# A change to a kernel

A Trainium2 kernel in raw Bass. Each change is traced through the code before it is run; then its result is given, and at the end why.

## The inputs

From the reference program:

~~~python
D_MODEL = 1024
BATCH = 1
SEQ = 512
DEPTH = 1
D_MIX = D_MODEL
ATT_WIDTH = D_MIX // 2
HGRN_WIDTH = D_MIX - ATT_WIDTH
ATT_HEADS = 4
ATT_VDIM = ATT_WIDTH // ATT_HEADS
ATT_QKDIM = ATT_VDIM // 2
HGRN_HEADS = 4
HGRN_VDIM = HGRN_WIDTH // HGRN_HEADS
HGRN_EXPAND = 128
HGRN_FDIM = HGRN_HEADS * HGRN_EXPAND
N_GROUPS = 4
EXPERTS_PER_GROUP = 8
TOP_K = 2
D_EXPERT = 512
ROPE_THETA = 10000.0
NORM_EPS = 1e-6
SUBLN_EPS = 1e-5
Q_BLOCK = 128
CHUNK = 64
IN_COLS = 3 * ATT_WIDTH + 3 * HGRN_FDIM + 2 * HGRN_WIDTH
kernel_name = 'hymba_diffattn_hgrn2_hmoe_encoder'
_drawn_inputs = setup_inputs
def setup_inputs(seed: int = 0) -> dict:
    key = jax.random.key(seed)
    ks = jax.random.split(key, 20)
    f32 = jnp.float32
    nrm = lambda k, shp, s: jax.random.normal(k, shp, f32) * s
    L, D, G, E, F = DEPTH, D_MODEL, N_GROUPS, EXPERTS_PER_GROUP, D_EXPERT
    return {
        'x': nrm(ks[0], (BATCH, SEQ, D), 1.0),
        'w_in': nrm(ks[1], (L, D, IN_COLS), D ** -0.5),
        'w_out': nrm(ks[2], (L, D_MIX, D), D_MIX ** -0.5),
        'g_mix': 1.0 + nrm(ks[3], (L, D), 0.02),
        'lam_params': nrm(ks[4], (L, 4, ATT_QKDIM), 0.1),
        'subln_g': 1.0 + nrm(ks[5], (L, ATT_VDIM), 0.02),
        'hgrn_gnorm_g': 1.0 + nrm(ks[6], (L, HGRN_VDIM), 0.02),
        'hgrn_lb': nrm(ks[7], (2, L + 1, HGRN_FDIM), 0.1),
        'g_ffn': 1.0 + nrm(ks[8], (L, D), 0.02),
        'w_gr': nrm(ks[9], (L, D, G), D ** -0.5),
        'b_gr': nrm(ks[10], (L, G), 0.01),
        'w_er': nrm(ks[11], (L, G, D, E), D ** -0.5),
        'b_er': nrm(ks[12], (L, G, E), 0.01),
        'w_gate': nrm(ks[13], (L, G, E, D, F), D ** -0.5),
        'w_up': nrm(ks[14], (L, G, E, D, F), D ** -0.5),
        'w_down': nrm(ks[15], (L, G, E, F, D), F ** -0.5),
        'g_final': 1.0 + nrm(ks[16], (D,), 0.02),
    }
def setup_inputs(seed=0):
    import zlib
    import numpy as np
    out = dict(_drawn_inputs(seed))
    spreads = {}
    factors = {'lam_params': 91.472,
     'subln_g': 8.564,
     'hgrn_gnorm_g': 12.247,
     'hgrn_lb': 6.718,
     'b_gr': 24.059,
     'b_er': 19.931,
     'g_final': 23.401,
     'g_ffn': 5.352}
    for name, (base, spread) in spreads.items():
        noise = np.random.default_rng([zlib.crc32(name.encode()), seed]).standard_normal(out[name].shape)
        drawn = base * np.exp(spread * noise) if base else spread * noise
        out[name] = __import__('jax').numpy.asarray(drawn.astype(out[name].dtype))
    for name, factor in factors.items():
        out[name] = (out[name] * factor).astype(out[name].dtype)
    return out
~~~

## The kernel

This version passes the check below. Parts that the changes do not touch are left out, as marked.

~~~python
from contextlib import ExitStack
import concourse.bass as bass
import numpy as np
from concourse import mybir
ALU = mybir.AluOpType
ACT = mybir.ActivationFunctionType
F32 = mybir.dt.float32
I32 = mybir.dt.int32
X = mybir.AxisListType.X
P = 128
T = 512
D = 1024
NT = T // P
NK = D // P
H = 4
HD = 128
QD = 64
SLICES = 8
NG, NE, NX = 4, 8, 32
F = 512
# ... lines 21 to 30 left out
def small_constants():
# ... lines 32 to 36 left out
    named = {
        "ident": np.eye(P),
# ... lines 39 to 43 left out
        "key4": every(np.arange(NG, 0, -1)),
# ... lines 45 to 51 left out
    at, n = {}, 0
    for name, a in named.items():
        at[name] = (n, a.shape[1])
        n += a.shape[1]
    return np.concatenate([np.asarray(a, np.float32) for a in named.values()], 1), at
# ... lines 57 to 70 left out
def slot_rows():
    token = np.arange(T).reshape(NT, P).T
    rows = np.zeros((P, NT, 2, 4), np.int32)
    rows[..., 0] = token[:, :, None]
    rows[..., 1] = 2 * token[:, :, None] + np.arange(2)
# ... lines 76 to 86 stand in the diff
    scratch_t = nc.dram_tensor("slot_table", [TABW * CAP, 4], I32, kind="Internal").ap()
    scratch_y = nc.dram_tensor("pair_rows", [2 * T, D], F32, kind="Internal").ap()
    w_in = a["w_in"][0].rearrange("(k p) (s h c) -> k p s h c", p=P, s=SLICES, h=H)
    w_out = a["w_out"][0].rearrange("(k p) n -> p k n", p=P)
    w_gate = a["w_gate"][0].rearrange("g e (p k) f -> (g e) p (k f)", p=P)
    w_up = a["w_up"][0].rearrange("g e (p k) f -> (g e) p (k f)", p=P)
    w_down = a["w_down"][0].rearrange("g e (p k) d -> (g e) p (k d)", p=P)
    x_tiles = a["x"][0].rearrange("(j p) d -> p j d", p=P)
    out_tiles = out[0].rearrange("(j p) d -> p j d", p=P)
    ctx = ExitStack()
    with ctx:
        KB = 1024
        base = (nc.sbuf_base + 31) // 32 * 32
        end = nc.sbuf_usable_end - base
        def region(start, stop):
            cursor = [start]
            def place(name, shape, dt=F32):
                size = 4 * int(np.prod(shape))
                at = cursor[0]
                cursor[0] += (size + 31) // 32 * 32
                assert cursor[0] <= stop, (name, cursor[0], stop)
                return nc.alloc_sbuf_tensor_at(name, [P, *shape], dt, offset=base + at)
            return place
        x_sb = region(0, 16 * KB)("x_sb", [NT, D])
        mixer_x = region(0, 16 * KB)
        decay = mixer_x("decay", [2, 8, P])
        ke = mixer_x("ke", [2, 7, P])
        hT = region(16 * KB, 32 * KB)("hT", [NK, T])
        WE = 3 * NK * F
        ring_at = region(32 * KB, 128 * KB)
        ring = [ring_at(f"ring{p}", [WE]) for p in range(2)]
        front0 = region(32 * KB, 80 * KB)
# ... lines 119 to 125 left out
        kend = front0("kend", [2, P])
        state = front0("state", [P])
        front1 = region(80 * KB, 128 * KB)
        w_sb = front1("w_sb", [NK * SLICES * P])
        qk = front1("qk", [NT, 2 * HD])
# ... lines 131 to 136 stand in the diff
        g_ffn = keep("g_ffn_sb", [D])
        g_fin = keep("g_fin_sb", [D])
        cols = keep("cols", [NK + 2])
        lam = keep("lam", [8])
        stat = keep("stat", [64])
        br = keep("br", [NG + NX])
# ... lines 143 to 150 left out
        shared = 128 * KB + sum(
            (4 * n + 31) // 32 * 32 for n in
            (sum(n for _, n in const_at.values()), D, D, NK + 2, 8, 64, NG + NX, TABW * 4, NT * 8, NT * 2,
             MAXB - NX + 1, 2, 2, 2, 8))
        front2 = region(shared, end)
        catT = front2("catT", [2 * H, T])
        qe = front2("qe", [3, 8, P])
        x2_pad = front2("x2_pad", [KB])
        lb1 = x2_pad[:, :].rearrange("p (d n) -> p d n", d=2)
        sg = front2("sg", [NT, 4, P])
        lb = front2("lb", [2, H * HD])
# ... lines 162 to 164 left out
        square = front2("square", [D])
# ... lines 166 to 170 left out
        route_at = region(shared + 32 * KB, end)
        x2 = region(shared + 16 * KB, shared + 32 * KB)("x2", [NT, D])
        moe = region(shared, shared + 32 * KB)
        xg = [moe(f"xg{p}", [D]) for p in range(2)]
        xT = [moe(f"xT{p}", [NK, CAP]) for p in range(2)]
# ... lines 176 to 178 left out
        ysb = [moe(f"ysb{p}", [D]) for p in range(2)]
        wr = region(shared, shared + 16 * KB)
        logit = route_at("logit", [NT, NG + NX])
# ... lines 182 to 189 left out
        ps = ctx.enter_context(nc.psum_tensor("ps", [P, 8, 512], F32))
# ... lines 191 to 193 left out
        ident, before, ones = cc("ident"), cc("before"), cc("ones")
        router = wr("router", [NK, NG + NX])
        def sem(name):
            return ctx.enter_context(nc.semaphore(name))
        const_in = sem("const_in")
        x_in = sem("x_in")
        x_again = sem("x_again")
        tables_in = sem("tables_in")
        w_landed = [sem(f"w_landed{n}") for n in range(2)]
        wout_in = sem("wout_in")
        router_in = sem("router_in")
        table_clear = sem("table_clear")
        rows_out = sem("rows_out")
        slots_out = sem("slots_out")
        tab_in = sem("tab_in")
        gate_in = [sem(f"gate_in{p}") for p in range(2)]
        up_in = [sem(f"up_in{p}") for p in range(2)]
        down_in = [sem(f"down_in{p}") for p in range(2)]
        gathered = [sem(f"gathered{p}") for p in range(2)]
# ... lines 213 to 218 left out
        x_rstd = sem("x_rstd")
# ... lines 220 to 224 left out
        p0_left = sem("p0_left")
        p1_left = sem("p1_left")
        roped = sem("roped")
        gated = sem("gated")
        logged = sem("logged")
        taken = sem("taken")
        turned_ps = sem("turned_ps")
# ... lines 232 to 237 left out
        att_pv = sem("att_pv")
# ... lines 239 to 248 left out
        chunk_ps = sem("chunk_ps")
        chunk_o = sem("chunk_o")
        chunk_s = sem("chunk_s")
        head_sq = sem("head_sq")
        head_rstd = sem("head_rstd")
        head_norm = sem("head_norm")
# ... lines 255 to 260 stand in the diff
        f_normed = sem("f_normed")
        f_turned = sem("f_turned")
        f_turned_sb = sem("f_turned_sb")
        logits_ps = sem("logits_ps")
        route = sem("route")
        route_exp = sem("route_exp")
        ranked = sem("ranked")
        routed = sem("routed")
        idx_ready = sem("idx_ready")
        sidx_ready = sem("sidx_ready")
# ... lines 271 to 275 left out
        hid_done = sem("hid_done")
# ... lines 277 to 286 left out
        block = ctx.enter_context(nc.Block())
        N_CONST = 10
        STEPS = 8
        chunk_of = lambda i: i if i < NT else 2 * NT - 1 - i
        s_before = lambda i: i - (i > NT - 1)
# ... lines 292 to 297 stand in the diff
            for j in range(NT):
                sp.dma_start(x_sb[:, j, :], x_tiles[:, j, :]).then_inc(x_in, 16)
            sp.dma_start(cst[:, :], a["c_small"]).then_inc(const_in, 16)
            sp.dma_start(cols[:, 0:NK], a["g_mix"][0].rearrange("(k p) -> p k", p=P),
                         allow_slow_non_contiguous=True).then_inc(const_in, 16)
            sp.dma_start(cols[:, NK:NK + 1], a["subln_g"][0].rearrange("(p o) -> p o", o=1),
                         allow_slow_non_contiguous=True).then_inc(const_in, 16)
            sp.dma_start(cols[:, NK + 1:NK + 2], a["hgrn_gnorm_g"][0].rearrange("(p o) -> p o", o=1),
                         allow_slow_non_contiguous=True).then_inc(const_in, 16)
            def load_head(h, n):
                for k in range(NK):
                    at = (2 * k + n) * 4 * P
                    sp.dma_start(w_sb[:, at:at + 4 * P].rearrange("p (s c) -> p s c", s=4),
# ... lines 311 to 314 left out
            for d in range(2):
                for r, to in ((0, lb[:, d, :]), (1, lb1[:, d, :])):
                    sp.dma_start(to, a["hgrn_lb"][d, r:r + 1, :].to_broadcast([P, H * HD])).then_inc(const_in, 16)
            sp.dma_start(br[:, 0:NG], a["b_gr"].to_broadcast([P, NG])).then_inc(const_in, 16)
# ... lines 319 to 321 left out
            sp.dma_start(br[:, NG:], a["b_er"].rearrange("l g e -> l (g e)").to_broadcast([P, NX])).then_inc(tables_in, 16)
            sp.dma_start(g_ffn[:, :], a["g_ffn"].to_broadcast([P, D])).then_inc(tables_in, 16)
            sp.dma_start(g_fin[:, :], a["g_final"].rearrange("(o n) -> o n", o=1).to_broadcast([P, D])).then_inc(tables_in, 16)
            sp.dma_start(rows[:, :, :, :].rearrange("p a b c -> p (a b c)"), a["c_rows"]).then_inc(tables_in, 16)
            sp.dma_start(scratch_t, a["c_empty"]).then_inc(table_clear, 16)
            with sp.Fori(1, H) as h:
                for n in range(2):
# ... lines 329 to 339 stand in the diff
            def load_down(p, e):
                sp.dma_start(ring[p][:, 2 * NK * F:], w_down[e]).then_inc(down_in[p], 16)
            load_in(0, 0)
            load_down(0, 0)
            sp.wait_ge(mixed, 2 * NT)
            sp.dma_start(router[:, :, 0:NG], a["w_gr"][0].rearrange("(k p) g -> p k g", p=P)).then_inc(router_in, 16)
            for g in range(NG):
                sp.dma_start(router[:, :, NG + g * NE:NG + (g + 1) * NE],
                             a["w_er"][0, g].rearrange("(k p) e -> p k e", p=P)).then_inc(router_in, 16)
            load_in(1, 1)
            load_down(1, 1)
            for j in range(NT):
                sp.wait_ge(f_normed, j + 1)
                sp.dma_start(scratch_h[j * P:(j + 1) * P, :], x2[:, j, :]).then_inc(rows_out, 16)
            sp.wait_ge(slots_out, 2 * NT * 16)
            by_slot = scratch_t.rearrange("(b s) w -> s b w", s=CAP)
            for half in range(2):
                sp.dma_start(tab[half * CAP:(half + 1) * CAP, :, :], by_slot).then_inc(tab_in, 16)
# ... lines 358 to 365 left out
            sp.wait_ge(routed, 1)
# ... lines 367 to 376 left out
            for j in range(NT):
                sp.wait_ge(l_out, j + 1)
                sp.dma_start(out_tiles[:, j, :], x_sb[:, j, :]).then_inc(stored, 16)
            sp.wait_ge(stored, NT * 16)
        @block.gpsimd
        def _(pool):
            def rsqrt(dst, src):
                return pool.tensor_tensor(dst, src, cc("power")[:, 0:dst.shape[-1]], ALU.pow)
            pool.wait_ge(const_in, N_CONST * 16)
            pool.wait_ge(x_sq, NT)
            pool.tensor_scalar(stat[:, 4:8], stat[:, 0:4], 1.0 / D, 1e-6, ALU.mult, ALU.add).then_inc(x_rstd, 1)
# ... lines 388 to 401 stand in the diff
                    kT = turned[:, 3 + d, c * P:(c + 1) * P]
                    pool.wait_ge(decayed, h * STEPS + i + 1)
                    if i >= 2:
                        pool.wait_ge(pairs_ps, h * STEPS + i - 1)
                        pool.wait_ge(kend_ps, h * STEPS + i - 1)
                    pool.tensor_tensor(ke[:, b, :, :], decay[:, b, 1:8, :], kT.unsqueeze(1).to_broadcast([P, 7, P]),
# ... lines 408 to 417 stand in the diff
                pool.tensor_scalar(stat[:, 40 + j:41 + j], stat[:, 36 + j:37 + j], 1.0 / D, 1e-6, ALU.mult, ALU.add).then_inc(f_rstd, 1)
                pool.wait_ge(f_rstd, 2 * j + 1)
                rsqrt(stat[:, 44 + j:45 + j], stat[:, 40 + j:41 + j]).then_inc(f_rstd, 1)
            pool.wait_ge(table_clear, 16)
            pool.wait_ge(routed, 1)
            for j in range(NT):
                for c in range(2):
                    pool.indirect_dma_start(scratch_t, bass.IndirectOffsetOnAxis(ap=pos[:, j, c:c + 1], axis=0),
                                            rows[:, j, c, :], None).then_inc(slots_out, 16)
            pool.wait_ge(tab_in, 32)
# ... lines 428 to 434 stand in the diff
                b = 2 * t + p
                pool.wait_ge(xT_ps, b + 1)
                gather(b + PREF, p)
# ... lines 438 to 444 stand in the diff
                                        ysb[p][0:CAP, :], None, bounds_check=2 * T - 1,
                                        oob_is_err=False).then_inc(scattered[p], 16)
            gather(0, 0)
            gather(1, 1)
            for p in range(2):
# ... lines 450 to 462 left out
            for j in range(NT):
                pool.wait_ge(l_sq, j + 1)
                pool.tensor_scalar(stat[:, 52 + j:53 + j], stat[:, 48 + j:49 + j], 1.0 / D, 1e-6, ALU.mult, ALU.add).then_inc(l_rstd, 1)
                pool.wait_ge(l_rstd, 2 * j + 1)
                rsqrt(stat[:, 56 + j:57 + j], stat[:, 52 + j:53 + j]).then_inc(l_rstd, 1)
        R = {}
        @block.vector
        def _(dve):
# ... lines 471 to 480 left out
            dve.tensor_reduce(lam[:, 0:2], square[:, 256:384].rearrange("p (a c) -> p a c", a=2), X, ALU.add).then_inc(prep, 1)
            dve.tensor_tensor(lb[:, :, :].rearrange("p a b -> p (a b)"), x2_pad[:, :],
                              lb[:, :, :].rearrange("p a b -> p (a b)"), ALU.subtract).then_inc(prep, 1)
            dve.wait_ge(lb_exp, 2)
            dve.tensor_scalar(lb[:, :, :], lb[:, :, :], 1.0, None, ALU.add).then_inc(prep, 1)
# ... lines 486 to 489 left out
            dve.tensor_scalar(lam[:, 4:5], lam[:, 5:6], -LAMBDA_INIT, None, ALU.add).then_inc(prep, 1)
            dve.tensor_scalar(cols[:, NK:NK + 1], cols[:, NK:NK + 1], 1.0 - LAMBDA_INIT, None, ALU.mult).then_inc(prep, 1)
            dve.wait_ge(prep, 8)
            dve.wait_ge(tables_in, 8 * 16)
            def leave_piece(g, q):
                n, j = q // NT, q % NT
                if n == 0:
# ... lines 497 to 502 left out
                    dve.wait_ge(p0_left, g * 2 * NT + 2 * (j + 1))
                    if not isinstance(g, int) and j == 0:
                        dve.wait_ge(turned_ps, g * 5 - 3)
# ... lines 506 to 512 left out
                    dve.tensor_tensor(xo, xo, turn[:, :, :], ALU.add).then_inc(roped, 1)
# ... lines 514 to 516 left out
                dve.wait_ge(p1_left, g * 3 * NT + 3 * (j + 1))
                dve.tensor_scalar(sg[:, j, :, :], sg[:, j, :, :], 1.0, None, ALU.add).then_inc(gated, 1)
                dve.wait_ge(gated, g0 + 1)
                dve.reciprocal(sg[:, j, :, :], sg[:, j, :, :]).then_inc(gated, 1)
                dve.wait_ge(gated, g0 + 2)
                dve.tensor_scalar(kk, kk, -1.0, 1.0, ALU.mult, ALU.add).then_inc(gated, 1)
                dve.tensor_tensor(sg[:, j, 0, :], sg[:, j, 0, :], vq[:, j, P:], ALU.mult).then_inc(gated, 1)
                dve.wait_ge(gated, g0 + 3)
                cols_h = slice(0, P) if isinstance(g, int) else bass.ds(g * P, P)
                dve.tensor_tensor(lbk[:, :, :], lb[:, :, cols_h], kk, ALU.mult).then_inc(gated, 1)
                dve.tensor_tensor(sg[:, j, 3, :], sg[:, j, 3, :], ig[:, j, P:], ALU.mult).then_inc(gated, 1)
                dve.wait_ge(gated, g0 + 5)
                dve.tensor_tensor(kk, kk, lbk[:, :, :], ALU.subtract).then_inc(gated, 1)
            def head(h, ahead):
# ... lines 531 to 536 stand in the diff
                    dve.tensor_reduce(mx, ps[:, 2:4, :], X, ALU.max).then_inc(att_steps, 1)
                    dve.wait_ge(att_steps, n + 1)
                    dve.tensor_scalar(nb(j), mx, -SCALE, None, ALU.mult).then_inc(att_steps, 1)
                    dve.wait_ge(att_exp, h * 2 * NT + 2 * j + 2)
                    dve.reciprocal(rl(j), al(j)).then_inc(att_steps, 1)
# ... lines 542 to 544 left out
                    dve.scalar_tensor_tensor(probs[:, j % 2, 0, :], probs[:, j % 2, 1, :], ratio, probs[:, j % 2, 0, :],
                                             ALU.mult, ALU.add).then_inc(att_steps, 1)
# ... lines 547 to 551 left out
                for i in range(STEPS):
# ... lines 553 to 561 left out
                    dve.tensor_reduce(pairs_sb[:, i % 2, :], picked[:, :, :].rearrange("p l t -> p t l"), X, ALU.add).then_inc(pairs_left, 1)
# ... lines 563 to 570 left out
                dve.tensor_tensor(sq[:, 0:4, :], oa[:, :, :], oa[:, :, :], ALU.mult).then_inc(head_sq, 1)
                dve.tensor_tensor(sq[:, 4:8, :], oh[:, :, :], oh[:, :, :], ALU.mult).then_inc(head_sq, 1)
                dve.wait_ge(head_sq, h * 4 + 2)
                dve.tensor_reduce(stat[:, 12:16], sq[:, 0:4, :], X, ALU.add).then_inc(head_sq, 1)
                dve.tensor_reduce(stat[:, 16:20], sq[:, 4:8, :], X, ALU.add).then_inc(head_sq, 1)
                leave_slot(NT + STEPS - 1)
                dve.wait_ge(head_rstd, h * 3 + 3)
                dve.tensor_tensor(oa[:, :, :], oa[:, :, :], stat[:, 28:32].unsqueeze(2).to_broadcast([P, NT, P]),
                                  ALU.mult).then_inc(head_norm, 1)
                dve.tensor_tensor(oh[:, :, :], oh[:, :, :], stat[:, 32:36].unsqueeze(2).to_broadcast([P, NT, P]),
                                  ALU.mult).then_inc(head_norm, 1)
                dve.wait_ge(taken, h * 3 + 3)
                dve.wait_ge(head_norm, h * 3 + 2)
                dve.tensor_tensor(oh[:, :, :], oh[:, :, :], gate_now[:, :, :], ALU.mult).then_inc(head_norm, 1)
                leave_slot(NT + STEPS)
            def leave_att(h, j):
                if j == 0:
                    dve.wait_ge(head_turned, h * 2)
                dve.wait_ge(att_pv, h * NT + j + 1)
                dve.tensor_scalar(oa[:, j, :], ps[:, 6 + j % 2, 0:P], rl(j)[:, 0:1], None, ALU.mult).then_inc(att_o, 1)
            def scale_q(h, i):
# ... lines 592 to 594 left out
                if i >= 3:
                    dve.wait_ge(chunk_ps, h * STEPS + i - 2)
# ... lines 597 to 601 left out
            def leave_chunk(h, i):
                d, c = i // NT, chunk_of(i)
                dve.wait_ge(chunk_ps, h * STEPS + i + 1)
                if d == 0:
                    dve.tensor_copy(oh[:, c, :], ps[:, 7, 0:P]).then_inc(chunk_o, 1)
                else:
                    dve.wait_ge(chunk_o, h * STEPS + i)
                    dve.tensor_tensor(oh[:, c, :], oh[:, c, :], ps[:, 7, 0:P], ALU.add).then_inc(chunk_o, 1)
# ... lines 610 to 612 left out
                    if i:
                        dve.wait_ge(chunk_s, h * 6 + s_before(i))
                    dve.tensor_copy(state[:, :], ps[:, 7, P:2 * P]).then_inc(chunk_s, 1)
                else:
                    dve.wait_ge(dec_kept, h * STEPS + i + 1)
# ... lines 618 to 639 stand in the diff
                ins.then_inc(route, 1)
                dve.wait_ge(route, count[0])
                if name:
# ... lines 643 to 650 stand in the diff
            gd = r_a[:, 0:NT * NG].rearrange("p (j g) -> p j g", j=NT)
            go = r_b[:, 0:NT * NG].rearrange("p (j g) -> p j g", j=NT)
            gmax, kmax, psum_g, m1, m2 = (rs[:, n:n + NT] for n in (0, 4, 8, 12, 24))
            dlt, x12, pg, w1, w2 = (rs[:, n:n + NT] for n in (16, 20, 28, 32, 36))
            step(dve.tensor_reduce(gmax, lg, X, ALU.max))
            step(dve.tensor_tensor(gd, lg, bt(t4(gmax), NT, NG), ALU.subtract), "gdiff")
# ... lines 657 to 661 left out
            first_of(go, lg, gmax, "key4", NG)
            by_group = slot[:, :, :].rearrange("p j (g e) -> p j g e", g=NG)
            for g in range(NG):
# ... lines 665 to 667 left out
            step(dve.tensor_tensor(es, by_group[:, :, 0, :], by_group[:, :, 1, :], ALU.add))
            step(dve.tensor_tensor(es, es, by_group[:, :, 2, :], ALU.add))
            step(dve.tensor_tensor(es, es, by_group[:, :, 3, :], ALU.add))
# ... lines 671 to 674 left out
            step(dve.scalar_tensor_tensor(es, o1, NEG, es, ALU.mult, ALU.add))
# ... lines 676 to 678 left out
            for c, o in ((0, o1), (1, o2)):
                for g in range(NG):
                    step(dve.tensor_tensor(po[:, c, :, g * NE:(g + 1) * NE], o, bt(go[:, :, g:g + 1], NT, NE), ALU.mult))
            step(dve.tensor_tensor(member[:, :, :], po[:, 0, :, :], po[:, 1, :, :], ALU.add), "member")
            dve.wait_ge(route_exp, 2)
            step(dve.tensor_reduce(psum_g, gd, X, ALU.add))
            step(dve.reciprocal(pg, psum_g))
            step(dve.tensor_scalar(w1, x12, 1.0, None, ALU.add))
# ... lines 687 to 692 left out
            dve.wait_ge(ranked, 1)
# ... lines 694 to 699 left out
            step(dve.tensor_reduce(nx, w7, X, ALU.add))
            ww = wide[:, :].rearrange("p (e j) -> p e j", j=NX)
            step(dve.tensor_tensor(ww, bt(nx.unsqueeze(1), NX, NX), cc("le").rearrange("p (e j) -> p e j", j=NX), ALU.mult))
            step(dve.tensor_reduce(oend, ww, X, ALU.add))
            step(dve.tensor_tensor(jump, oend, nx, ALU.subtract))
            step(dve.scalar_tensor_tensor(jump, jump, float(CAP), cc("jump0"), ALU.mult, ALU.add))
# ... lines 706 to 708 left out
            step(dve.tensor_tensor(slot[:, :, :], slot[:, :, :], bt(cc("base").unsqueeze(1), NT, NX), ALU.add))
            step(dve.tensor_tensor(slot[:, :, :], slot[:, :, :], big, ALU.add))
            for c in range(2):
                step(dve.tensor_tensor(big, po[:, c, :, :], slot[:, :, :], ALU.mult))
                step(dve.tensor_reduce(rs[:, 40 + 4 * c:44 + 4 * c], big, X, ALU.add))
                step(dve.tensor_copy(pos[:, :, c:c + 1].rearrange("p j o -> p (j o)"), rs[:, 40 + 4 * c:44 + 4 * c]))
            nov = MAXB - NX
            wo = wide[:, 0:nov * NX].rearrange("p (j e) -> p j e", e=NX)
            step(dve.tensor_tensor(wo, bt(cc("jj").unsqueeze(2), nov, NX), bt(oend.unsqueeze(1), nov, NX), ALU.is_ge))
            step(dve.tensor_reduce(rs[:, 64:64 + nov], wo, X, ALU.add))
            step(dve.tensor_scalar(rs[:, 64:64 + nov], rs[:, 64:64 + nov], float(NX - 1), None, ALU.min))
            step(dve.tensor_copy(eid[:, 0:nov], rs[:, 64:64 + nov]))
            dve.tensor_copy(eid[:, nov:nov + 1], oend[:, NX - 1:NX]).then_inc(routed, 1)
            dve.wait_ge(tab_in, 32)
            def expert(t, p, first):
# ... lines 724 to 727 left out
                dve.scalar_tensor_tensor(hid[p][CAP:P, :], ps[CAP:P, 2 + p, :], wslot[CAP:P, p, :], sl[p][CAP:P, :],
                                         ALU.mult, ALU.mult).then_inc(hid_done, 1)
# ... lines 730 to 738 left out
            dve.wait_ge(routed, 1)
# ... lines 740 to 744 left out
            for j in range(NT):
                dve.wait_ge(y_in, NT * 16)
                dve.tensor_tensor(x_sb[:, j, :], x_sb[:, j, :], y_pairs[:, j, 0, :], ALU.add).then_inc(summed, 1)
                dve.wait_ge(summed, 2 * j + 1)
                dve.tensor_tensor(x_sb[:, j, :], x_sb[:, j, :], y_pairs[:, j, 1, :], ALU.add).then_inc(summed, 1)
            for j in range(NT):
                dve.wait_ge(l_rstd, 2 * j + 2)
                dve.scalar_tensor_tensor(x_sb[:, j, :], x_sb[:, j, :], stat[:, 56 + j:57 + j], g_fin[:, :],
                                         ALU.mult, ALU.mult).then_inc(l_out, 1)
        @block.scalar
        def _(act):
            for j in range(NT):
# ... lines 757 to 759 left out
                act.activation(catT[:, 0:2, :].rearrange("p a b -> p (a b)"), x_sb[:, j, :], ACT.Square,
                               accum_out=stat[:, j:j + 1]).then_inc(x_sq, 1)
            act.wait_ge(x_rstd, 2)
            for j in range(NT):
                act.activation(x_sb[:, j, :], x_sb[:, j, :], ACT.Copy, scale=stat[:, 8 + j:9 + j]).then_inc(x_normed, 1)
# ... lines 765 to 768 left out
            for k in range(NK):
                act.wait_ge(x_turned, k + 1)
                ins = act.activation(hT[:, k, :], ps[:, k % 2, :], ACT.Copy, scale=cols[:, k:k + 1])
                ins.then_inc(head_done if k == NK - 1 else hT_ready, 1)
            def leave_piece(g, q):
                n, j = q // NT, q % NT
                bank = ps[:, j % 2, :]
                act.wait_ge(projected, g * 2 * NT + q + 1)
                if n == 0:
                    if not isinstance(g, int) and j == 0:
                        act.wait_ge(taken, g * 3 - 2)
                        act.wait_ge(turned_ps, g * 5)
                    act.activation(vq[:, j, :], bank[:, 256:512], ACT.Copy).then_inc(p0_left, 1)
                    act.activation(sg[:, j, 0, :], bank[:, 384:512], ACT.Exp, scale=-1.0).then_inc(p0_left, 1)
                    return
                if not isinstance(g, int) and j == 0:
                    act.wait_ge(taken, g * 3)
                    act.wait_ge(logged, g)
                act.activation(sg[:, j, 1:3, :], bank[:, 0:256], ACT.Exp, scale=-1.0).then_inc(p1_left, 1)
                act.activation(sg[:, j, 3, :], bank[:, 384:512], ACT.Exp, scale=-1.0).then_inc(p1_left, 1)
                act.activation(ig[:, j, :], bank[:, 256:512], ACT.Copy).then_inc(p1_left, 1)
            def head(h, ahead):
                def leave_slot(s):
                    for q in pieces_of[s] if ahead else ():
                        leave_piece(h + 1, q)
                def leave_turn(n):
                    act.wait_ge(turned_ps, h * 5 + n + 1)
                    act.activation(turned[:, n, :], ps[:, 4 + n % 4, :], ACT.Copy).then_inc(turned_sb, 1)
# ... lines 797 to 802 left out
                for j in range(NT):
# ... lines 804 to 815 left out
                    if j >= 2:
                        act.wait_ge(att_pv, h * NT + j - 1)
                    act.activation(probsT[:, j % 2, :], ps[:, 4 + j % 2, :], ACT.Copy).then_inc(probsT_sb, 1)
# ... lines 819 to 828 left out
                for i in range(STEPS):
# ... lines 830 to 832 left out
                    if i >= 2:
                        act.wait_ge(chunk_ps, h * STEPS + i - 1)
                    act.activation(kend[:, i % 2, :], ps[:, 6, 0:P], ACT.Copy).then_inc(kend_left, 1)
# ... lines 836 to 838 left out
                at = (lambda o: slice(h + o, h + o + 1)) if isinstance(h, int) else (lambda o: bass.ds(h + o, 1))
                act.activation(catT[:, at(0), :].rearrange("p a t -> p (a t)"), ps[:, 6, :], ACT.Copy,
                               scale=cols[:, NK:NK + 1]).then_inc(cat_a, 1)
                act.wait_ge(head_turned, h * 2 + 2)
                act.activation(catT[:, at(H), :].rearrange("p a t -> p (a t)"), ps[:, 7, :], ACT.Copy,
                               scale=cols[:, NK + 1:NK + 2]).then_inc(head_done, 1)
            for q in range(2 * NT):
                leave_piece(0, q)
# ... lines 847 to 860 stand in the diff
            act.activation(rs[:, 20:24], rs[:, 16:20], ACT.Exp).then_inc(route_exp, 1)
            def leave_xT(b, p):
                act.wait_ge(xT_ps, b + 1)
                act.activation(xT[p][:, :, :].rearrange("p k s -> p (k s)"), ps[:, p, :], ACT.Copy).then_inc(xT_sb, 1)
            def expert(t, p, first):
# ... lines 866 to 870 left out
                act.activation(hidT[p][:, :, :].rearrange("p k s -> p (k s)"), ps[:, 4 + p, 0:NF * CAP], ACT.Copy).then_inc(hidT_sb, 1)
# ... lines 872 to 874 left out
                act.activation(ysb[p][0:CAP, 0:F], ps[0:CAP, 6 + p, :], ACT.Copy).then_inc(y_lo, 1)
# ... lines 876 to 886 left out
            for j in range(NT):
# ... lines 888 to 890 left out
                act.activation(ring[1][:, 0:D], x_sb[:, j, :], ACT.Square, accum_out=stat[:, 48 + j:49 + j]).then_inc(l_sq, 1)
        @block.tensor
        def _(pe):
            pe.wait_ge(const_in, N_CONST * 16)
            for k in range(NK):
# ... lines 896 to 899 left out
                for j in range(NT):
                    ins = pe.transpose(ps[:, k % 2, j * P:(j + 1) * P], x_sb[:, j, k * P:(k + 1) * P], ident)
                ins.then_inc(x_turned, 1)
            def part(g, u):
                q = u // 2
                n, j = q // NT, q % NT
                if u % 2 == 0:
                    if j == 0:
                        pe.wait_ge(w_landed[n], g * NK * 16 + NK * 16)
                    if n == 0 and j < 2:
                        if not isinstance(g, int):
                            pe.wait_ge(p1_left, g * 3 * NT + 3 * (j - 1))
                    elif n == 0 or j < 2:
                        pe.wait_ge(roped, g * 4 * NT + 4 * (j - 1 + NT * n))
                    else:
                        pe.wait_ge(p1_left, g * 3 * NT + 3 * (j - 1))
                for k in range(u % 2 * NK // 2, (u % 2 + 1) * NK // 2):
                    ins = pe.matmul(ps[:, j % 2, :], hT[:, k, j * P:(j + 1) * P],
# ... lines 918 to 927 stand in the diff
                        ins = pe.transpose(ps[:, 4 + n % 4, j * P:(j + 1) * P], src, ident)
                    ins.then_inc(turned_ps, 1)
                def values(j):
                    pe.wait_ge(probsT_sb, h * NT + j + 1)
                    pe.wait_ge(taken, h * 3 + 1)
# ... lines 933 to 937 left out
                    ins.then_inc(att_pv, 1)
# ... lines 939 to 942 left out
                for j in range(NT):
# ... lines 944 to 950 left out
                    if j == 0:
                        pe.wait_ge(gated, h * 7 * NT + 7 * NT)
# ... lines 953 to 961 left out
                    for c in range(NT):
                        ins = pe.transpose(ps[:, 4 + j % 2, c * P:(c + 1) * P], probs[:, j % 2, 0, c * P:(c + 1) * P], ident)
# ... lines 964 to 977 left out
                def chunk(i):
# ... lines 979 to 981 left out
                    if i == 0:
                        pe.wait_ge(att_o, h * NT + NT)
                        pe.wait_ge(taken, h * 3 + 2)
# ... lines 985 to 993 left out
                    ins.then_inc(chunk_ps, 1)
                decay_sums(0)
                values(NT - 1)
                for i in range(STEPS):
# ... lines 998 to 1018 left out
                    pe.transpose(ps[:, 6, 0:P], ke[:, i % 2, 6, :], ident).then_inc(kend_ps, 1)
# ... lines 1020 to 1023 left out
                for n, src in enumerate((oa, oh)):
                    pe.wait_ge(head_norm, h * 3 + (1 if n == 0 else 3))
                    for j in range(NT):
                        ins = pe.transpose(ps[:, 6 + n, j * P:(j + 1) * P], src[:, j, :], ident)
                    ins.then_inc(head_turned, 1)
            pe.wait_ge(head_done, 1)
            for u in range(4 * NT):
                part(0, u)
            with pe.Fori(0, H - 1) as h:
                head(h, True)
# ... lines 1034 to 1061 stand in the diff
                    ins = pe.matmul(ps[:, 3, j * NX:(j + 1) * NX], before if i == j else ones, member[:, i, :],
# ... lines 1063 to 1069 stand in the diff
                ins.then_inc(xT_ps, 1)
            def expert(t, p, first):
                b = 2 * t + p
                pe.wait_ge(xT_sb, b + 1)
                pe.wait_ge(gate_in[p], 16 * t + 16)
                pe.wait_ge(up_in[p], 16 * t + 16)
                for k in range(NK):
                    for n in range(2):
                        ins = pe.matmul(ps[n * CAP:(n + 1) * CAP, 2 + p, :], xT[p][:, k, :],
# ... lines 1079 to 1085 stand in the diff
                ins.then_inc(hidT_ps, 1)
                pe.wait_ge(hidT_sb, b + 1)
                pe.wait_ge(down_in[p], 16 * t + 16)
                if not first:
                    pe.wait_ge(y_lo, b - 1)
                    pe.wait_ge(y_hi, b - 1)
                for k in range(NF):
                    for n in range(2):
                        at = 2 * NK * F + k * D + n * 512
                        ins = pe.matmul(ps[n * CAP:(n + 1) * CAP, 6 + p, :], hidT[p][:, k, :], ring[p][:, at:at + 512],
# ... lines 1096 to 1103 left out
            pe.wait_ge(routed, 1)
# ... lines 1105 to 1109 left out
_INS = ["x", "w_in", "w_out", "g_mix", "lam_params", "subln_g", "hgrn_gnorm_g", "hgrn_lb", "g_ffn",
        "w_gr", "b_gr", "w_er", "b_er", "w_gate", "w_up", "w_down", "g_final"]
def kernel(**inputs):
# ... lines 1113 to 1122 left out
    out = nc.dram_tensor("out_0", (1, T, D), F32, kind="ExternalOutput").ap()
# ... lines 1124 to 1126 left out
~~~

## The check

Each version is built for the chip and then run in the instruction-level simulator with its race detector on. The run must end, and the outputs must be finite and agree with the reference within bounds. A version can fail by a data race, a semaphore race, a deadlock, NaN or inf, wrong values, a read of memory that it has not written, or a refusal by the build. The simulator fills memory that was never written with NaN and refuses most reads of bytes that still belong to an earlier tile.

## Change 1, to the kernel above

~~~diff
--- before.py
+++ after.py
@@ -76,11 +76,11 @@
     empty = np.zeros((TABW * CAP, 4), np.int32)
     empty[:, 1] = NOPAIR
     return rows.reshape(P, -1), empty
-def wait_apart(eng, held, n, sem, value):
-    if not isinstance(value, int):
-        value = eng.to_reg(value)
+def wait_apart(eng, held, n, *waits):
+    waits = [(sem, v if isinstance(v, int) else eng.to_reg(v)) for sem, v in waits]
     eng.wait_ge(held, n)
-    eng.wait_ge(sem, value)
+    for sem, v in waits:
+        eng.wait_ge(sem, v)
 def encoder_block(nc, a, out):
     const_at = small_constants()[1]
     scratch_h = nc.dram_tensor("normed_rows", [T, D], F32, kind="Internal").ap()
@@ -131,6 +131,7 @@
         vq = front1("vq", [NT, 2 * HD])
         ig = front1("ig", [NT, 2 * HD])
         lng = front1("lng", [NT, 2, P])
+        x_part = region(80 * KB + 4 * NK * SLICES * P, 128 * KB)("x_part", [NT - 1, D])
         y_pairs = region(32 * KB, 64 * KB)("y_pairs", [NT, 2, D])
         keep = region(128 * KB, end)
         cst = keep("cst", [sum(n for _, n in const_at.values())])
@@ -255,6 +256,8 @@
         head_turned = sem("head_turned")
         cat_a = sem("cat_a")
         mixed = sem("mixed")
+        mixed_part = sem("mixed_part")
+        part_added = sem("part_added")
         residual = sem("residual")
         f_sq = sem("f_sq")
         f_rstd = sem("f_rstd")
@@ -292,6 +295,12 @@
         LAST = (NT - 1, 2 * NT - 1)
         PARTS = (2, 2, 2, 2, 1, 1, 1, 1, 1, 1, 1, 1, 0)
         parts_of = [range(sum(PARTS[:s]), sum(PARTS[:s + 1])) for s in range(len(PARTS))]
+        LAST_PARTS = (0, 2, 2, 2, 1, 1, 1, 1, 1, 1, 1, 1, 2)
+        last_parts_of = [range(sum(LAST_PARTS[:s]), sum(LAST_PARTS[:s + 1])) for s in range(len(PARTS))]
+        last_pieces_of = [[u // 2 for u in r if u % 2] for r in last_parts_of]
+        EARLY = [k for k in range(2 * H) if k % H < H - 1]
+        LATE = [k for k in range(2 * H) if k % H == H - 1]
+        part_x = lambda j: x_part[:, j, :] if j < NT - 1 else x2_pad[:, :]
         pieces_of = [[u // 2 for u in r if u % 2] for r in parts_of]
         @block.sync
         def _(sp):
@@ -329,11 +338,14 @@
                     sp.wait_ge(projected, h * 8 - 4 + 4 * n)
                     load_head(h, n)
             sp.wait_ge(projected, H * 8)
-            sp.dma_start(w_sb[:, :].rearrange("p (k n) -> p k n", k=NK), w_out).then_inc(wout_in, 16)
+            for k in EARLY + LATE:
+                sp.dma_start(w_sb[:, k * D:(k + 1) * D], w_out[:, k, :]).then_inc(wout_in, 16)
+            sp.wait_ge(turned_ps, 5 * H - 3)
+            sp.wait_ge(taken, 3 * H)
+            for j in range(NT):
+                sp.dma_start(part_x(j), x_tiles[:, j, :]).then_inc(x_again, 16)
             sp.wait_ge(head_done, H + 1)
             sp.wait_ge(cat_a, H)
-            for j in range(NT):
-                sp.dma_start(x_sb[:, j, :], x_tiles[:, j, :]).then_inc(x_again, 16)
             def load_in(p, e):
                 sp.dma_start(ring[p][:, 0:NK * F], w_gate[e]).then_inc(gate_in[p], 16)
                 sp.dma_start(ring[p][:, NK * F:2 * NK * F], w_up[e]).then_inc(up_in[p], 16)
@@ -388,14 +400,11 @@
             pool.wait_ge(x_rstd, 1)
             rsqrt(stat[:, 8:12], stat[:, 4:8]).then_inc(x_rstd, 1)
             with pool.Fori(0, H) as h:
-                pool.wait_ge(att_pv, h * NT)
-                pool.wait_ge(p0_left, h * 2 * NT + 2 * NT)
+                wait_apart(pool, x_rstd, 2, (att_pv, h * NT), (p0_left, h * 2 * NT + 2 * NT))
                 pool.tensor_copy(va_now[:, :, :], vq[:, :, 0:P]).then_inc(taken, 1)
-                pool.wait_ge(chunk_ps, h * STEPS)
-                pool.wait_ge(p1_left, h * 3 * NT + 3 * NT)
+                wait_apart(pool, x_rstd, 2, (chunk_ps, h * STEPS), (p1_left, h * 3 * NT + 3 * NT))
                 pool.tensor_copy(hi_now[:, :, :], ig[:, :, 0:P]).then_inc(taken, 1)
-                pool.wait_ge(head_norm, h * 3)
-                pool.wait_ge(gated, h * 7 * NT + 7 * NT)
+                wait_apart(pool, x_rstd, 2, (head_norm, h * 3), (gated, h * 7 * NT + 7 * NT))
                 pool.tensor_copy(gate_now[:, :, :], sg[:, :, 3, :]).then_inc(taken, 1)
                 for i in range(STEPS):
                     d, c, b = i // NT, chunk_of(i), i % 2
@@ -408,10 +417,10 @@
                                        ALU.mult).then_inc(k_scaled, 1)
                     last = P - 1 if d == 0 else 0
                     pool.tensor_copy(dec[:, i:i + 1], decay[:, b, 0, last:last + 1]).then_inc(dec_kept, 1)
-                wait_apart(pool, x_rstd, 2, head_sq, h * 4 + 4)
+                wait_apart(pool, x_rstd, 2, (head_sq, h * 4 + 4))
                 pool.tensor_scalar(stat[:, 20:24], stat[:, 12:16], 1.0 / HD, 1e-5, ALU.mult, ALU.add).then_inc(head_rstd, 1)
                 pool.tensor_scalar(stat[:, 24:28], stat[:, 16:20], 1.0 / HD, 1e-6, ALU.mult, ALU.add).then_inc(head_rstd, 1)
-                wait_apart(pool, x_rstd, 2, head_rstd, h * 3 + 2)
+                wait_apart(pool, x_rstd, 2, (head_rstd, h * 3 + 2))
                 rsqrt(stat[:, 28:36], stat[:, 20:28]).then_inc(head_rstd, 1)
             for j in range(NT):
                 pool.wait_ge(f_sq, j + 1)
@@ -428,7 +437,7 @@
             pool.wait_ge(rows_out, NT * 16)
             def gather(b, p):
                 pool.tensor_copy(idx_g[0:CAP, p, :], tab[0:CAP, b, 0:1]).then_inc(idx_ready, 1)
-                wait_apart(pool, routed, 1, idx_ready, b + 1)
+                wait_apart(pool, routed, 1, (idx_ready, b + 1))
                 pool.indirect_dma_start(xg[p][0:CAP, :], None, scratch_h,
                                         bass.IndirectOffsetOnAxis(ap=idx_g[0:CAP, p, :], axis=0)).then_inc(gathered[p], 16)
             def scatter(t, p, first):
@@ -438,7 +447,7 @@
                 if not first:
                     pool.wait_ge(scattered[p], 16 * t)
                 pool.tensor_copy(idx_s[0:CAP, p, :], tab[0:CAP, b, 1:2]).then_inc(sidx_ready, 1)
-                wait_apart(pool, routed, 1, sidx_ready, b + 1)
+                wait_apart(pool, routed, 1, (sidx_ready, b + 1))
                 pool.wait_ge(y_lo, b + 1)
                 pool.wait_ge(y_hi, b + 1)
                 pool.indirect_dma_start(scratch_y, bass.IndirectOffsetOnAxis(ap=idx_s[0:CAP, p, :], axis=0),
@@ -531,6 +540,11 @@
                 def leave_slot(s):
                     for q in pieces_of[s] if ahead else ():
                         leave_piece(h + 1, q)
+                    for q in () if ahead else last_pieces_of[s]:
+                        xs = part_x(q // 2)[:, q % 2 * 512:(q % 2 + 1) * 512]
+                        dve.wait_ge(x_again, NT * 16)
+                        dve.wait_ge(mixed_part, q + 1)
+                        dve.tensor_tensor(xs, xs, ps[:, q % 2, :], ALU.add).then_inc(part_added, 1)
                 for j in range(NT):
                     n = h * 5 * NT + 5 * j
                     dve.wait_ge(scored, h * NT + j + 1)
@@ -618,22 +632,24 @@
                     dve.wait_ge(chunk_s, h * 6 + s_before(i))
                     dve.scalar_tensor_tensor(state[:, :], state[:, :], dec[:, i:i + 1], ps[:, 7, P:2 * P],
                                              ALU.mult, ALU.add).then_inc(chunk_s, 1)
+            def norm_rows(j):
+                dve.wait_ge(residual, j + 1)
+                dve.wait_ge(f_rstd, 2 * j + 2)
+                dve.scalar_tensor_tensor(x2[:, j, :], x_sb[:, j, :], stat[:, 44 + j:45 + j], g_ffn[:, :],
+                                         ALU.mult, ALU.mult).then_inc(f_normed, 1)
             for q in range(2 * NT):
                 leave_piece(0, q)
             with dve.Fori(0, H - 1) as h:
                 head(h, True)
             head(H - 1, False)
             for j in range(NT):
-                for n in range(2):
-                    dve.wait_ge(x_again, NT * 16)
-                    dve.wait_ge(mixed, 2 * j + n + 1)
-                    xs = x_sb[:, j, n * 512:(n + 1) * 512]
-                    dve.tensor_tensor(xs, xs, ps[:, 2 * j + n, :], ALU.add).then_inc(residual, 1)
-            for j in range(NT):
-                dve.wait_ge(residual, 2 * j + 2)
-                dve.wait_ge(f_rstd, 2 * j + 2)
-                dve.scalar_tensor_tensor(x2[:, j, :], x_sb[:, j, :], stat[:, 44 + j:45 + j], g_ffn[:, :],
-                                         ALU.mult, ALU.mult).then_inc(f_normed, 1)
+                dve.wait_ge(part_added, 2 * NT)
+                dve.wait_ge(mixed, 2 * j + 2)
+                dve.tensor_tensor(x_sb[:, j, :], part_x(j), ps[:, 2 * j:2 * j + 2, :].rearrange("p a b -> p (a b)"),
+                                  ALU.add).then_inc(residual, 1)
+                if j:
+                    norm_rows(j - 1)
+            norm_rows(NT - 1)
             count = [0]
             def step(ins, name=None):
                 count[0] += 1
@@ -643,8 +659,8 @@
                     assert R.setdefault(name, count[0]) == count[0], (name, count[0])
             bt = lambda ap, *s: ap.to_broadcast([P, *s])
             t4 = lambda ap: ap.unsqueeze(2)
-            dve.wait_ge(logits_ps, 1)
-            step(dve.tensor_tensor(logit[:, :, :], ps[:, 2, 0:NT * (NG + NX)].rearrange("p (j n) -> p j n", j=NT),
+            dve.wait_ge(logits_ps, NT)
+            step(dve.tensor_tensor(logit[:, :, :], ps[:, 0:2 * NT:2, 0:NG + NX],
                                    bt(br[:, :].unsqueeze(1), NT, NG + NX), ALU.add))
             lg = logit[:, :, 0:NG]
             le_ = logit[:, :, NG:]
@@ -847,14 +863,19 @@
             with act.Fori(0, H - 1) as h:
                 head(h, True)
             head(H - 1, False)
-            for j in range(NT):
-                act.wait_ge(residual, 2 * j + 2)
+            def leave_normed(j):
+                for n in range(2):
+                    act.wait_ge(f_turned, 2 * j + n + 1)
+                    act.activation(hT[:, 4 * n:4 * n + 4, j * P:(j + 1) * P],
+                                   ps[:, 2 * j + n, :].rearrange("p (k t) -> p k t", k=4), ACT.Copy).then_inc(f_turned_sb, 1)
+            for j in range(NT):
+                act.wait_ge(residual, j + 1)
                 if j:
                     act.wait_ge(f_sq, j)
                 act.activation(square[:, :], x_sb[:, j, :], ACT.Square, accum_out=stat[:, 36 + j:37 + j]).then_inc(f_sq, 1)
-            for k in range(NK):
-                act.wait_ge(f_turned, k + 1)
-                act.activation(hT[:, k, :], ps[:, k % 2, :], ACT.Copy).then_inc(f_turned_sb, 1)
+                if j:
+                    leave_normed(j - 1)
+            leave_normed(NT - 1)
             act.wait_ge(route, R["gdiff"])
             act.activation(r_a[:, 0:NT * NG], r_a[:, 0:NT * NG], ACT.Exp).then_inc(route_exp, 1)
             act.wait_ge(route, R["ediff"])
@@ -918,10 +939,27 @@
                                     w_sb[:, (2 * k + n) * 512:(2 * k + n + 1) * 512], start=k == 0, stop=k == NK - 1)
                 if u % 2:
                     ins.then_inc(projected, 1)
+            def mix(q, bank, chunks, start, stop):
+                for k in chunks:
+                    at = k * D + q % 2 * 512
+                    ins = pe.matmul(ps[:, bank, :], catT[:, k, q // 2 * P:(q // 2 + 1) * P], w_sb[:, at:at + 512],
+                                    start=start and k == chunks[0], stop=stop and k == chunks[-1])
+                return ins
             def head(h, ahead):
                 def parts(s):
                     for u in parts_of[s] if ahead else ():
                         part(h + 1, u)
+                    for u in () if ahead else last_parts_of[s]:
+                        q = u // 2
+                        if u == 0:
+                            pe.wait_ge(wout_in, len(EARLY) * 16)
+                            pe.wait_ge(p1_left, H * 3 * NT)
+                            pe.wait_ge(cat_a, H - 1)
+                        if u % 2 == 0 and q >= 2:
+                            pe.wait_ge(part_added, q - 1)
+                        ins = mix(q, q % 2, EARLY[u % 2 * 3:u % 2 * 3 + 3], u % 2 == 0, u % 2 == 1)
+                        if u % 2:
+                            ins.then_inc(mixed_part, 1)
                 def turned_back(n):
                     for j in range(NT):
                         src = qk[:, j, n * P:(n + 1) * P] if n < 2 else sg[:, j, n - 2, :]
@@ -1034,28 +1072,28 @@
             head(H - 1, False)
             pe.wait_ge(head_done, H + 1)
             pe.wait_ge(cat_a, H)
-            pe.wait_ge(wout_in, 16)
-            wo = w_sb[:, :].rearrange("p (k n) -> p k n", k=NK)
-            for j in range(NT):
+            pe.wait_ge(wout_in, 2 * H * 16)
+            pe.wait_ge(part_added, 2 * NT)
+            for q in range(2 * NT):
+                mix(q, q, LATE, True, True).then_inc(mixed, 1)
+            def logits(j):
+                pe.wait_ge(f_turned_sb, 2 * j + 2)
+                for k in range(NK):
+                    ins = pe.matmul(ps[:, 2 * j, 0:NG + NX], hT[:, k, j * P:(j + 1) * P],
+                                    router[:, k, :], start=k == 0, stop=k == NK - 1)
+                ins.then_inc(logits_ps, 1)
+            for j in range(NT):
+                pe.wait_ge(f_normed, j + 1)
                 for n in range(2):
-                    for k in range(NK):
-                        ins = pe.matmul(ps[:, 2 * j + n, :], catT[:, k, j * P:(j + 1) * P], wo[:, k, n * 512:(n + 1) * 512],
-                                        start=k == 0, stop=k == NK - 1)
-                    ins.then_inc(mixed, 1)
-            pe.wait_ge(f_normed, NT)
-            for k in range(NK):
-                if k >= 2:
-                    pe.wait_ge(f_turned_sb, k - 1)
-                for j in range(NT):
-                    ins = pe.transpose(ps[:, k % 2, j * P:(j + 1) * P], x2[:, j, k * P:(k + 1) * P], ident)
-                ins.then_inc(f_turned, 1)
-            pe.wait_ge(f_turned_sb, NK)
-            pe.wait_ge(router_in, (1 + NG) * 16)
-            for j in range(NT):
-                for k in range(NK):
-                    ins = pe.matmul(ps[:, 2, j * (NG + NX):(j + 1) * (NG + NX)], hT[:, k, j * P:(j + 1) * P],
-                                    router[:, k, :], start=k == 0, stop=k == NK - 1)
-            ins.then_inc(logits_ps, 1)
+                    for k in range(4):
+                        at = (4 * n + k) * P
+                        ins = pe.transpose(ps[:, 2 * j + n, k * P:(k + 1) * P], x2[:, j, at:at + P], ident)
+                    ins.then_inc(f_turned, 1)
+                if j == 1:
+                    pe.wait_ge(router_in, (1 + NG) * 16)
+                if j:
+                    logits(j - 1)
+            logits(NT - 1)
             pe.wait_ge(route, R["member"])
             for j in range(NT + 1):
                 for i in range(min(j + 1, NT)):
@@ -1063,7 +1101,7 @@
                                     start=i == 0, stop=i == min(j, NT - 1))
             ins.then_inc(ranked, 1)
             def turn_rows(b, p, t):
-                wait_apart(pe, ranked, 1, gathered[p], 16 * t + 16)
+                wait_apart(pe, ranked, 1, (gathered[p], 16 * t + 16))
                 for k in range(NK):
                     ins = pe.transpose(ps[:, p, k * CAP:(k + 1) * CAP],
                                        xg[p][0:CAP, :].rearrange("s (f k) -> s k f", k=NK)[:, k, :], ident[0:CAP, 0:CAP])
@@ -1079,7 +1117,7 @@
                                         ring[p][:, (n * NK + k) * F:(n * NK + k + 1) * F], start=k == 0, stop=k == NK - 1)
                 ins.then_inc(gate_up, 1)
                 turn_rows(b + 1, 1 - p, t + p)
-                wait_apart(pe, ranked, 1, hid_done, b + 1)
+                wait_apart(pe, ranked, 1, (hid_done, b + 1))
                 for k in range(NF):
                     ins = pe.transpose(ps[:, 4 + p, k * CAP:(k + 1) * CAP],
                                        hid[p][CAP:P, :].rearrange("s (f k) -> s k f", k=NF)[:, k, :], ident[CAP:P, CAP:P])
~~~

### Trace

1. The hunks in order.
- `wait_apart` takes several (sem, value) pairs.
- `x_part` is placed at 112 KiB, shape `[NT - 1, D]`.
- Semaphores `mixed_part` and `part_added` are new.
- `LAST_PARTS`, `EARLY`, `LATE` and `part_x` are new.
- SP splits `w_out` into eight DMAs on `wout_in`, and loads x early into `part_x(j)` on `x_again`.
- Pool waits are regrouped.
- DVE adds partial sums from banks 0 and 1 in the last head, makes one residual add per j over banks 2j and 2j+1, interleaves `norm_rows`, and reads logits from even banks.
- ACT writes hT by row tile.
- PE gets `mix`, early parts in the last head, LATE sums into banks 0 to 7, per-j transposes and `logits(j)`.

2. Space. `w_sb` is 4*8*8*128 = 32 KiB, at 80 to 112 KiB. `qk` takes 112 to 116, `vq` 116 to 120, `ig` 120 to 124, and `lng` (4*2*128*4 = 4 KiB) takes 124 to 128. `x_part` is 3*1024*4 = 12 KiB, at 112 to 124, so the assertion at 128 holds. `x2_pad` follows catT (16 KiB) and qe (12 KiB), so it sits at shared+28 KiB and is exactly `x2[:, 3, :]`.

3. Do the early x loads overwrite live data? `turned_ps >= 17` means two turns of head 3 (15+2) are done; these read `qk` for n < 2. `taken >= 12` covers the three Pool copies of each head. The last waits for `gated` 3*28+28 = 112, after the DVE multiplies that read `vq[:, j, P:]` and `ig[:, j, P:]`. The first two read the other halves. `x2_pad` was last used in the DVE preparation, before any `gated`. This closes for the printed users.

4. Parts schedule. `LAST_PARTS` sums to 0+2+2+2+8+2 = 16 = 4*NT. Slot 1 holds q=0, slot 2 q=1, slot 3 q=2, slots 4 and 5 q=3, and slot 12 q=7. At q=2 PE waits `part_added >= 1`, which is DVE's q=0. At q=7 it waits for 6. DVE at q waits `mixed_part >= q+1`. Bank q%2 is therefore reused only after its add. Chunks are k = 0,1,2 then 4,5,6, one accumulation group per q with `start` on the first and `stop` on the last. `p1_left >= 48` frees banks 0 and 1 from projection. `x_again` depends on Pool copies at the start of head 3, which do not wait on these slots. No cycle shows.

5. Are catT chunks 4, 5 and 6 ready? `cat_a >= 3` covers 0, 1 and 2. Chunk 6 is written by the following ACT instruction, which increments `head_done` (needs 4). A wait on it may stand in the left-out lines of PE `head`; the printed lines do not settle it.

6. Is `w_sb` there for the early part? The writer is:
`for k in EARLY + LATE: sp.dma_start(w_sb[...], w_out[:, k, :]).then_inc(wout_in, 16)`.
The order is k = 0,1,2,4,5,6,3,7, eight DMAs without a wait between them, bringing 128 in total. PE waits `wout_in, len(EARLY) * 16` = 96 and then reads chunks 0,1,2.
Can increments other than the six EARLY ones meet 96? The Trainium skill, on DMA, says that completion is not FIFO per issuing engine, and that with several DMAs in flight on one semaphore a later one's engine increments can fill the count of an earlier one. For example, engine increments of k=3 and k=7 can fill in for missing ones of k=5 and k=6: the wait passes with k=5 and k=6 not fully landed. Nothing holds back the LATE DMAs until 96 is seen.
The following `wait_ge(wout_in, 2 * H * 16)` = 128 is the full total and is sound, but it stands after the early reads. So the 96 wait is one that different increments can meet, and the reads of `w_sb` behind it are not ordered with their writes.

7. The other DMA waits. `const_in` is waited at 160, the total of ten. `x_again` is waited at 64, the total of four, even inside a loop. `router_in` is waited at 80, the total of five. The 96 wait is a partial count over DMAs in flight together, unlike these.

8. `x_part` afterwards. The last reader is DVE: `dve.tensor_tensor(x_sb[:, j, :], part_x(j), ps[...])` after `mixed >= 2j+2`. SP runs `sp.wait_ge(mixed, 2 * NT)`, five router DMAs, `load_in(1, 1)`, then `load_down(1, 1)`. `ring[1]` spans 80 to 128 KiB; `ring[p][:, 2 * NK * F:]` starts 8192*4 = 32 KiB in, at 112 KiB, and runs to 128. That is all of `x_part`. Does SP wait for `residual`? The lines from `def load_down` to `load_down(1, 1)` are printed and hold no such wait. PE's eight LATE sums also do not wait for `residual`: they go to eight separate banks, so `mixed` can reach 8 before j=0 is added. The reads of `part_x(0..2)` are unordered against this DMA: a second fault, a data race, met later.

9. `x_sb` overlaps `decay` and `ke`. DVE writes it after `mixed`, which follows `head_done` H+1, head_norm and head_rstd, so the last head's users are finished. `norm_rows(3)` writes the bytes of `part_x(3)` only after `residual >= 4`. This closes.

10. Banks after the mixer. The transposes of j write banks 2j and 2j+1 after `f_normed >= j+1`, which implies the residual add has read them. `logits(j)` writes bank 2j after `f_turned_sb >= 2j+2`. DVE reads `ps[:, 0:2*NT:2, 0:36]` after `logits_ps >= 4`. Router loads wait for all `mixed`, so the catT bytes under it are free. The `hT` columns are written by ACT after projection ended. ACT and DVE alternate j without a cycle: residual j+1, f_sq, f_rstd 2j, f_normed, f_turned.

11. Weighing. Two faults are found. The first met is the wait for 96 on `wout_in` with eight DMAs in flight, in the last head. The second is `load_down(1, 1)` over `x_part`, after the mixer. Both are missing orderings that a detector can report whatever the timing. The forecast is a semaphore race at `wout_in`; a detector that accepted the partial count would then meet the data race on 112 to 124 KiB.

Verdict before the run: it fails with a semaphore race (chance of passing: 4 in 100).

### Result

The version failed with a semaphore race.

~~~text
SemaphoreRace: PE (I-3099) waits for semaphore $106 wout_in >= 96, which can be met by SP (I-259) (incremented it to 16), SP (I-260) (incremented it to 32), SP (I-261) (incremented it to 48), SP (I-262) (incremented it to 64), SP (I-263) (incremented it to 80), SP (I-264) (incremented it to 96) and also by SP (I-261) (incremented it to 48), SP (I-262) (incremented it to 64), SP (I-263) (incremented it to 80), SP (I-264) (incremented it to 96), SP (I-265) (incremented it to 112), SP (I-266) (incremented it to 128): on hardware the wait may pass after either.
~~~

## Trying a fix

Step 6 found this fault: PE's wait `wout_in >= 96` can be met by SP I-259 to I-264 or by I-261 to I-266. EARLY needs its own total, so the LATE pair gets `wout_late`. Step 8's unordered `load_down(1, 1)` also needs a wait on `residual`.

~~~diff
--- before.py
+++ after.py
@@ -203,4 +203,5 @@
         w_landed = [sem(f"w_landed{n}") for n in range(2)]
         wout_in = sem("wout_in")
+        wout_late = sem("wout_late")
         router_in = sem("router_in")
         table_clear = sem("table_clear")
@@ -340,5 +341,5 @@
             sp.wait_ge(projected, H * 8)
             for k in EARLY + LATE:
-                sp.dma_start(w_sb[:, k * D:(k + 1) * D], w_out[:, k, :]).then_inc(wout_in, 16)
+                sp.dma_start(w_sb[:, k * D:(k + 1) * D], w_out[:, k, :]).then_inc(wout_in if k in EARLY else wout_late, 16)
             sp.wait_ge(turned_ps, 5 * H - 3)
             sp.wait_ge(taken, 3 * H)
@@ -360,4 +361,5 @@
                              a["w_er"][0, g].rearrange("(k p) e -> p k e", p=P)).then_inc(router_in, 16)
             load_in(1, 1)
+            sp.wait_ge(residual, NT - 1)
             load_down(1, 1)
             for j in range(NT):
@@ -1073,5 +1075,5 @@
             pe.wait_ge(head_done, H + 1)
             pe.wait_ge(cat_a, H)
-            pe.wait_ge(wout_in, 2 * H * 16)
+            pe.wait_ge(wout_late, len(LATE) * 16)
             pe.wait_ge(part_added, 2 * NT)
             for q in range(2 * NT):
~~~

Six DMAs now bring `wout_in` to exactly 96 and two bring `wout_late` to 32, so both PE waits are totals. `residual >= 3` puts the reads of `part_x(0)` to `part_x(2)` before the 112 to 128 KiB load; no residual add depends on that load, so no cycle shows. One semaphore is added. The main risk left is catT chunk 6, whose order against the early sums likely rests on a left-out wait. Passing is likelier than not. Chance of passing: 84 in 100.

The patched version passed the check.

The pass confirms that the `wout_in` race is gone; the version was not run on a chip. It cures the fault: 96 and 32 are full totals, and the late transfers may still land during the early sums. The `residual` wait mends what step 8 found, but no run tested it alone. It holds back `load_down(1, 1)` and also row tile 0's store behind it, which without the wait could overlap the third add. Chunk 6's order still rests on left-out lines.

## Why change 1 failed

Where DMAs increment a semaphore, an increment that a wait did not count is safe only when ordered after that wait or after the increments it counted; the LATE ones were ordered after neither. The Trainium skill's DMA page gives the reason: completion is not FIFO. Before the change one DMA filled `w_sb`, and PE waited for its full 16. On a chip PE could likewise multiply by weights that have not landed and give wrong sums.

The trace in hindsight. The trace's forecast was right, and step 6 decided it; its example leaves k=5 and k=6 not fully landed, the message's second set leaves out k=0 and k=1, and both meet the wait. In step 10, "f_rstd 2j" is the wait of `norm_rows(j - 1)`, which DVE runs in pass j; as a link in the chain of row tile j itself it is too low, since `norm_rows(j)` waits for `f_rstd, 2 * j + 2`. Step 5 left chunk 6 open; the patched version keeps the same early reads of chunks 4 to 6 and passes in the simulator. Step 7's total of ten for `const_in` rests partly on left-out lines.

Step 8's second fault, `load_down(1, 1)` over `x_part`, stands in the failing version's printed code, but no run reported it. In the patched version `sp.wait_ge(residual, NT - 1)` stands before that load, and three adds are enough: `part_x(3)` lies in `x2_pad`, outside `ring[1]`.

To carry over. When several DMAs increment one semaphore and a wait asks for less than their total, check that each increment it does not count is ordered after that wait or after the increments it counts. If one is not, give the early group its own semaphore, or hold the later DMAs back until the early ones have landed.
